# A change to a kernel

A Trainium2 kernel in raw Bass. Each change is traced through the code before it is run; then its result is given, and at the end why.

## The inputs

From the reference program:

~~~python
D_MODEL = 1024
BATCH = 1
SEQ = 512
DEPTH = 4
N_MIXERS = 3
EPS = 1e-6
CHUNK = 128
A_WIDTH = 2 * D_MODEL
A_GROUPS = 8
A_GROUP_DIM = A_WIDTH // A_GROUPS
HEAD_DIM = 128
B_HEADS = D_MODEL // HEAD_DIM
B_PATTERNS = ((128, 1), (512, 4), (2048, 16))
N_B_GROUPS = len(B_PATTERNS)
B_WIDTH = B_HEADS * HEAD_DIM
B_IN_WIDTH = 3 * N_B_GROUPS * B_WIDTH + B_WIDTH
ROPE_DIM = HEAD_DIM // 4
ROPE_THETA = 500000.0
POOL_SIZES = (2, 4, 8, 16)
N_POOL = len(POOL_SIZES)
C_WIDTH = 2 * D_MODEL
C_GROUP = C_WIDTH // N_POOL
N_A = (DEPTH + 2) // 3
N_B = (DEPTH + 1) // 3
N_C = DEPTH // 3
DEPTH_2 = 2
CHUNK_2 = 64
Q_BLOCK = 128
RMS_EPS = 1e-6
LN_EPS = 1e-5
ROPE_FRACTION = 4
DIFF_HEADS = D_MODEL // 256
DIFF_HEAD_DIM = 64
DIFF_WIDTH = DIFF_HEADS * 2 * DIFF_HEAD_DIM
CONV_CHANNELS = D_MODEL - DIFF_WIDTH
CONV_WIDTH = 31
SSM_CHANNELS = D_MODEL // 4
SSM_GROUP = 16
SSM_GROUPS = SSM_CHANNELS // SSM_GROUP
SSM_STATE = 64
DT_MIN = 1e-3
DT_MAX = 1e-1
MLA_V_DIM = 128
def setup_inputs(seed=0):
    out = dict(first_inputs(seed))
    for name, value in second_inputs(seed + 1).items():
        if name != "x":
            out[name + "_2"] = value
    return out
def setup_inputs(seed=0):
    import zlib
    import numpy as np
    out = dict(_drawn_inputs(seed))
    spreads = {}
    factors = {'b_q_gain': 4.858,
     'b_k_gain': 4.257,
     'l0_mix_post_2': 4.047,
     'l0_lambda_q1_2': 8.0,
     'l0_subln_2': 4.998,
     'l0_conv_ln_g_2': 5.233,
     'l0_conv_ln_b_2': 4.889,
     'l0_ffn_pre_2': 3.865,
     'l0_ffn_post_2': 5.583,
     'l1_mix_pre_2': 4.817,
     'l1_mix_post_2': 22.075,
     'l1_a_re_2': 64.0,
     'l1_a_im_2': 22.632,
     'l1_log_dt_2': 25.36,
     'l1_b_re_2': 29.488,
     'l1_b_im_2': 34.072,
     'l1_c_re_2': 29.472,
     'l1_c_im_2': 32.184,
     'l1_b_glu_2': 64.0,
     'l1_q_norm_2': 8.0,
     'l1_kv_norm_2': 6.965,
     'l1_ffn_pre_2': 14.516,
     'l1_ffn_post_2': 31.478}
    for name, (base, spread) in spreads.items():
        noise = np.random.default_rng([zlib.crc32(name.encode()), seed]).standard_normal(out[name].shape)
        drawn = base * np.exp(spread * noise) if base else spread * noise
        out[name] = __import__('jax').numpy.asarray(drawn.astype(out[name].dtype))
    for name, factor in factors.items():
        out[name] = (out[name] * factor).astype(out[name].dtype)
    return out
~~~

## The kernel

This version passes the check below. Parts that the changes do not touch are left out, as marked.

~~~python
import math
from contextlib import ExitStack
import numpy as np
import concourse.bass as bass
from concourse import mybir
from concourse.alu_op_type import AluOpType as ALU
ACT = mybir.ActivationFunctionType
AXIS = mybir.AxisListType
F32 = mybir.dt.float32
F32R = mybir.dt.float32r
I32 = mybir.dt.int32
P = 128
T = 512
D = 1024
KD = D // P
NBLK = T // P
# ... lines 17 to 30 left out
DIFF_HEADS, DIFF_DIM = 4, 64
CONV_TILES, CONV_WIDTH = 4, 31
SSM_TILES = 8
# ... lines 34 to 108 left out
def build(nc, stream, x_in, params_in, const_in, tables_in, ssm_in, x_out):
# ... lines 110 to 115 left out
    with ctx:
        x = sb("x", [P, KD, T])
        h_high = sb("h_high", [P, KD, T], F32R)
        h_low = sb("h_low", [P, KD, T], F32R)
        y_high = sb("y_high", [P, KD, T], F32R)
        y_low = sb("y_low", [P, KD, T], F32R)
# ... lines 122 to 126 left out
        table = sb("table", [P, 2176])
        root = sb("root", [P, T])
        rstd = sb("rstd", [P, T])
        full = sb("full", [P, 2, T])
        sq = sb("sq", [P, T])
        ssq = sb("ssq", [P, T])
# ... lines 133 to 138 left out
        ps = ctx.enter_context(nc.psum_tensor("ps", [P, 8, T], F32))
# ... lines 140 to 148 left out
        def par(name, i=0, n=1):
            return params[:, COLUMNS[name] + i:COLUMNS[name] + i + n]
# ... lines 151 to 163 left out
        y_high_done, y_low_done = sem("y_high_done"), sem("y_low_done")
# ... lines 165 to 196 left out
        o_e_done, o_lin, o_squared, o_sums, o_roots = sem("o_e_done"), sem("o_lin"), sem("o_squared"), sem("o_sums"), sem("o_roots")
        o_rstds, o_normed, o_n_high, o_n_low = sem("o_rstds"), sem("o_normed"), sem("o_n_high"), sem("o_n_low")
        o_rot, o_turned, o_cosed, o_roped = sem("o_rot"), sem("o_turned"), sem("o_cosed"), sem("o_roped")
        o_bu, o_ssm, o_cy, o_taken = sem("o_bu"), sem("o_ssm"), sem("o_cy"), sem("o_taken")
        o_z_high, o_z_low, o_sig, o_gated, o_small = sem("o_z_high"), sem("o_z_low"), sem("o_sig"), sem("o_gated"), sem("o_small")
# ... lines 202 to 219 left out
        def product(pe, u, bank, high, low, ready=None, tiles=KD, mid=None, begun=0):
# ... lines 221 to 296 left out
        def half_root(act, r, hf):
            nc.scalar.activation(norm_spare, con("eps"), ACT.Sqrt)
            act.wait_ge(norm_added, 2 * r + hf + 1)
            nc.scalar.activation(norm_roots[:, 2 * hf:2 * hf + 2], norm_sums_col[:, 2 * hf:2 * hf + 2], ACT.Sqrt,
                                 scale=1.0 / D, bias=con("eps")).then_inc(root_done, 1)
# ... lines 302 to 337 left out
        def low_of(dve, name, k):
            xk, gain, high, low = h_tile(name, k)
# ... lines 340 to 347 left out
        def half_low(dve, name, k, hf):
            xk, gain, high, low = h_tile(name, k)
# ... lines 350 to 360 left out
        def out_product(pe, o, first, y_base, tiles=KD, r=None, last=False, following=None):
# ... lines 362 to 379 left out
        def out_take(dve, o, first, target, fresh=False, r=None, classes=False, last=False, following=None):
            def body(loop, at):
                per = 4 if loop is not None else 0
                for j in range(4):
# ... lines 384 to 393 left out
                    elif classes:
                        ins = nc.vector.tensor_tensor(by_class(tile), by_class(tile), grouped(bank), ALU.add)
                    else:
                        ins = nc.vector.tensor_tensor(tile, tile, bank, ALU.add)
# ... lines 398 to 417 left out
        def a_tensor(pe, a, t, first, o, y_base, r, last=False, following=None):
# ... lines 419 to 464 left out
        def a_scalar(act, a, t, first, o, y_base, r, last=False, following=None):
# ... lines 466 to 498 left out
        def a_vector_part(dve, name, a, t, first, o, y_base, r, last=False, following=None):
# ... lines 500 to 522 left out
            for half in range(2):
                start = first + 16 + 24 * half
                with dve.Fori(0, 4) as i:
                    for j in range(2):
# ... lines 527 to 539 left out
                        bias = a_bs[:, bass.ds(i + 4 * half, 1)].to_broadcast([P, NBLK, P])
# ... lines 541 to 601 left out
        def b_tensor(pe, t, first, o, y_base, r, last=False, following=None):
# ... lines 603 to 637 left out
            for i in range(2):
# ... lines 639 to 644 left out
                for j, u in B_SLOTS:
                    unit = b_unit(first, i, j, u)
                    tile, s, tr, pv, kn = b_steps(j, u)
# ... lines 648 to 730 left out
        def b_scalar(act, first, o, y_base, r, last=False, following=None):
            norm_root(act, R_PRE["b"])
            for i in range(2):
                for n in range(len(B_TAIL) * i, 4 * B_PATTERNS):
                    split_high(act, Unit(first + n + AHEAD, i, B_HALF))
                for j, u in B_SLOTS:
                    unit = b_unit(first, i, j, u)
                    tile, s, tr, pv, kn = b_steps(j, u)
                    if b_split_unit(first, i, j, u) is not None:
                        split_high(act, b_split_unit(first, i, j, u) + AHEAD)
                    if unit is not None:
                        n = B_TILES * j + u
                        if j < BH:
# ... lines 744 to 752 left out
                            nc.scalar.activation(b_tile(j, u), ps[:, n % 2], ACT.Copy,
                                                 scale=gain).then_inc(b_gained, 1)
# ... lines 755 to 790 left out
        def b_vector(dve, first, o, y_base, r, last=False, following=None):
# ... lines 792 to 796 left out
            for i in range(2):
# ... lines 798 to 805 left out
                def gate(m):
# ... lines 807 to 813 left out
                def low(m):
                    n = BH * i + m
                    dve.wait_ge(y_high_done, y_base + n + 1)
                    nc.vector.tensor_tensor(y_low[:, n], full[:, m % 2], y_high[:, n].bitcast(F32),
                                            ALU.subtract).then_inc(y_low_done, 1)
# ... lines 819 to 825 left out
                for j, u in B_SLOTS:
                    unit = b_unit(first, i, j, u)
                    tile, s, tr, pv, kn = b_steps(j, u)
# ... lines 829 to 934 left out
        def tail_tensor(pe, name, o, first, y_base, tiles=KD, begun=0, banks=(6, 7, 6, 7)):
# ... lines 936 to 1004 left out
        def tail_scalar(act, name, o, first, target, split=0):
# ... lines 1006 to 1010 left out
            def square(q):
# ... lines 1012 to 1044 left out
        def tail_vector(dve, name, o, first, target, fresh, split=0, banks=(6, 7, 6, 7)):
# ... lines 1046 to 1058 left out
            def scale(k, hf):
# ... lines 1060 to 1070 left out
            def step(k, hf):
# ... lines 1072 to 1184 left out
        def c_scalar(act, first, o, y_base, r, following=None):
# ... lines 1186 to 1215 left out
        def c_vector(dve, first, o, y_base, following=None):
# ... lines 1217 to 1290 left out
        def f_tensor(pe, f, t, first, o, y_base, r, last=False):
# ... lines 1292 to 1315 left out
        def f_scalar(act, f, first, o, y_base, r, last=False):
# ... lines 1317 to 1340 left out
        def f_vector(dve, f, first, o, y_base, r, last=False):
# ... lines 1342 to 1378 left out
        E_END_SLOT, E_SUM_SLOT, E_HEAD_SLOT = (27, 35, 43, 47), (28, 36, 45, 48), (29, 37, 46, 49)
# ... lines 1380 to 1440 left out
        def e_tensor(pe, t, first, o, y_base, r, last=False):
# ... lines 1442 to 1457 left out
            for slot in range(E_SLOTS):
# ... lines 1459 to 1513 left out
                if s is not None:
# ... lines 1515 to 1526 left out
                    for c in range(2):
                        rows = slice(c * DIFF_DIM, (c + 1) * DIFF_DIM)
# ... lines 1529 to 1554 left out
                summed, norm = e_in(E_SUM_SLOT, slot), e_in(E_HEAD_SLOT, slot)
# ... lines 1556 to 1589 left out
        def e_scalar(act, first, o, y_base, r, last=False):
# ... lines 1591 to 1595 left out
            for slot in range(E_SLOTS):
# ... lines 1597 to 1612 left out
                summed, norm = e_in(E_SUM_SLOT, slot), e_in(E_HEAD_SLOT, slot)
                if tr is not None:
# ... lines 1615 to 1618 left out
                    nc.scalar.activation(e_wt[:, 0:width], ps[:, 6, 0:width], ACT.Copy).then_inc(e_wt_copied, 1)
                if s is not None:
# ... lines 1621 to 1623 left out
                    for c in range(2):
                        nc.scalar.activation(e_p[:, s % 2, c, 0:width], ps[:, 2 + 2 * (s % 2) + c, 0:width], ACT.Exp,
                                             bias=e_neg[:, s % 2, c:c + 1], scale=DIFF_DIM ** -0.5,
                                             accum_out=e_sum[:, h, b, c:c + 1]).then_inc(e_exp, 1)
                if end is not None:
# ... lines 1629 to 1631 left out
                    nc.scalar.activation(sq[:], ps[:, 7], ACT.Square).then_inc(e_o_copied, 1)
                    if end > 0:
                        act.wait_ge(e_y_full, E_Y_HEAD[end - 1] + 1)
                    nc.scalar.activation(e_osb, ps[:, 7], ACT.Copy).then_inc(e_o_copied, 1)
                if slot == E_NORM:
                    act.wait_ge(e_ln_rstd, 1)
                    nc.scalar.activation(e_lroot, e_larg, ACT.Sqrt, scale=1.0 / (CONV_TILES * P),
                                         bias=con("ln_eps")).then_inc(e_ln_root, 1)
# ... lines 1640 to 1644 left out
                if slot + 2 in E_DIAGONALS:
                    m, j0, j1 = E_DIAGONALS[slot + 2]
                    for j in range(j0, j1):
# ... lines 1648 to 1650 left out
                        nc.scalar.activation(e_diag[:, n % E_RING], ident, ACT.Copy,
                                             scale=par("dw_w", 31 * m + j)).then_inc(e_tapped, 1)
                if slot == 28:
                    act.wait_ge(e_added, E_PART)
                    nc.scalar.activation(e_acc[:, 2], ps[:, e_tap_bank(2)], ACT.Identity, bias=par("dw_b", 2)).then_inc(e_joined, 1)
                if slot == 41:
                    split_high(act, Unit(first + len(E_PLAN) + AHEAD))
                if slot == 45:
                    for m in range(CONV_TILES):
# ... lines 1660 to 1662 left out
                        nc.scalar.activation(e_prod[:, m % 2], e_acc[:, m], ACT.Square).then_inc(e_ln_squared, 1)
            for m in range(CONV_TILES):
                k = E_Y_CONV + m
                act.wait_ge(e_ln_scaled, m + 1)
                act.wait_ge(y_low_done, y_base + k - 1)
                nc.scalar.activation(full[:, k % 2], e_acc[:, m], ACT.Silu, scale=par("ln_g", m),
                                     bias=par("ln_b", m)).then_inc(e_y_full, 1)
                high(k)
            tail_scalar(act, "e", o, first + len(E_PLAN), e_yacc, split=1)
        def e_vector(dve, first, o, y_base, r, last=False):
            dve.wait_ge(table_loaded, 16 * (TABLED.index("e") + 1))
            def low(k):
                dve.wait_ge(y_high_done, y_base + k + 1)
                nc.vector.tensor_tensor(y_low[:, k], full[:, k % 2], y_high[:, k].bitcast(F32),
                                        ALU.subtract).then_inc(y_low_done, 1)
# ... lines 1678 to 1686 left out
            nc.vector.tensor_tensor(e_lsum[:, 0:1], e_lam[:, 1:2], e_lam[:, 0:1], ALU.subtract).then_inc(e_lam_done, 1)
            dve.wait_ge(e_lam_done, 3)
            nc.vector.tensor_scalar(e_neglam, e_lsum[:, 0:1], -LAM_INIT, None, op0=ALU.add).then_inc(e_lam_done, 1)
            for slot in range(E_SLOTS):
# ... lines 1691 to 1695 left out
                summed, norm, kept = e_in(E_SUM_SLOT, slot), e_in(E_HEAD_SLOT, slot), e_in(E_HEAD_SLOT, slot - 1)
# ... lines 1697 to 1712 left out
                if norm is not None:
                    dve.wait_ge(e_sub_root, norm + 1)
# ... lines 1715 to 1733 left out
                if n is not None:
# ... lines 1735 to 1738 left out
                    nc.vector.tensor_tensor(ssq[:], ps[:, n % 2], table[:, T:2 * T], ALU.mult).then_inc(e_turned, 1)
                    dve.wait_ge(e_turned, n + 1)
                    dve.wait_ge(e_cosed, n + 1)
                    nc.vector.tensor_tensor(e_qk[:, n], e_qk[:, n], ssq[:], ALU.add).then_inc(e_qk_done, 1)
# ... lines 1743 to 1808 left out
                if norm is not None:
                    k = E_Y_HEAD[norm]
                    dve.wait_ge(e_sub_spread, norm + 1)
                    dve.wait_ge(e_o_copied, 2 * norm + 2)
                    if k >= 2:
                        dve.wait_ge(y_low_done, y_base + k - 1)
                    nc.vector.scalar_tensor_tensor(out=full[:, k % 2], in0=e_osb, scalar=par("subln"),
                                                   in1=ps[:, e_sub_bank(norm)], op0=ALU.mult, op1=ALU.mult).then_inc(e_y_full, 1)
                if slot == 41:
                    split_low(dve, Unit(first + len(E_PLAN) + AHEAD))
            low(E_Y_HEAD[3])
            for m in range(CONV_TILES):
                low(E_Y_CONV + m)
            tail_vector(dve, "e", o, first + len(E_PLAN), e_yacc, True, split=1, banks=E_OUT_BANKS)
        def e_gpsimd(pool):
            pool.wait_ge(table_loaded, 16 * (TABLED.index("e") + 1))
            for slot in range(E_SLOTS):
                n = e_rot_tile(slot)
                if n is not None:
# ... lines 1828 to 1863 stand in the diff
        o_kn = view(0, MLA_HEADS, T)
        o_yacc = view(0, KD, T)
        o_v = view(3072, NBLK, O_WIDE)
# ... lines 1867 to 1869 left out
        o_us = view(9728, 2, T)
        o_e = view(10752, 2, 2, T)
        o_sg = o_e[:, 0]
        o_wt = work[:, 0:T]
        o_b = work[:, 512:1024].rearrange("p (g c s) -> p g c s", g=2, c=2)
        o_c = work[:, 1024:1536].rearrange("p (c j h) -> p c j h", c=2, j=SSM_TILES)
        o_tmp = work[:, 0:512]
        o_t = work[:, 1536:2048]
        o_ea = work[:, 2048:2304].rearrange("p (c j n) -> p c j n", c=2, j=SSM_TILES)
        o_eb = work[:, 1536:2048].rearrange("p (c j n) -> p c j n", c=2, j=SSM_TILES)
        o_made = view(5120, 5, 2, T)
        o_kept = nc.dram_tensor("o_turns", (SSM_TILES, P, 2 * T), F32, kind="Internal").ap()
        o_p = table[:, 2 * T:4 * T].rearrange("p (s t) -> p s t", s=2)
        o_a, o_s, o_w = root, rstd, ssq
        o_r = o_p[:, 0]
# ... lines 1885 to 1890 stand in the diff
        o_c8 = [view(12464 + 8 * n, 8) for n in range(10)]
        LN2_1, LN2_2 = 0.693359375, float(np.log(2.0)) - 0.693359375
        O_SOFT = 3
        O_STORED = 16 * (SSM_TILES - 2)
        O_EVENTS = o_events()
        TURN = 2 * np.pi
        TURN_1 = 6.28125
        TURN_2 = float(np.round((TURN - TURN_1) * 2 ** 18) / 2 ** 18)
        TURN_3 = TURN - TURN_1 - TURN_2
        ROUND = 1.5 * 2 ** 23
        def o_step(n):
            s, w, t, v = (m if 0 <= m < O_BLOCKS else None for m in (n, n - 1, n - 2, n - 3))
            end = v // NBLK if v is not None and v % NBLK == NBLK - 1 else None
            return s, w, t, v, end
# ... lines 1905 to 1911 stand in the diff
            return 7 if h < 2 or h % 2 else 0
        def o_score_bank(n):
            return 1 if n % 2 else 5
# ... lines 1915 to 1921 stand in the diff
                nc.tensor.matmul(bank, wh, h_low[:, k], start=False, stop=False)
                return nc.tensor.matmul(bank, wl, h_high[:, k], start=False, stop=stop)
# ... lines 1924 to 1926 left out
            for event, n in O_EVENTS:
                if event == "head":
                    head_tensor(pe, "f0", "o", first, (0, 1, 2, 3))
                if event == "u":
                    wait_lin(n)
                    product(pe, Unit(first + n), ps[:, o_bank(n)], h_high, h_low)
                if event == "bu":
                    if n == 0:
                        pe.wait_ge(o_us_scaled, 2)
                        pe.wait_ge(o_lin, 4)
                        pe.wait_ge(ssm_loaded, 16)
                    else:
                        pe.wait_ge(o_ssm, O_SSM * (n - 1) + O_BANKS)
                    rows = slice(32 * (n % 4), 32 * (n % 4) + 32)
                    for c in range(2):
                        mm = nc.tensor.matmul(ps[:, 2 + c], o_b[rows, n // 4, c], o_us[rows, n // 4], start=True,
                                              stop=True, tile_position=(32 * (n % 4), 0))
                    mm.then_inc(o_bu, 1)
                if event == "cy":
                    m = n
                    pe.wait_ge(o_ssm, O_SSM * (m + 1))
                    if m == 0:
                        pe.wait_ge(o_c_done, 6)
# ... lines 1950 to 1957 stand in the diff
                    pe.wait_ge(o_squared, 1 if n == 0 else 3)
                    tiles = (0,) if n == 0 else (1, 2)
# ... lines 1960 to 1964 left out
                if event == "norm":
# ... lines 1966 to 1996 left out
                if event == "uq":
# ... lines 1998 to 2008 left out
                    pe.wait_ge(o_lin, O_Q_LIN[n] + 3)
                    turn(n + 1, ps[:, o_turn_bank(n)], o_q[:, n % 2, 2])
                if event == "step":
                    s, w, tr, v, end = o_step(n)
                    if v is not None:
                        h, b = divmod(v, NBLK)
                        pe.wait_ge(o_wt_copied, v + 1)
                        if b == 0 and h > 0 and h != 2:
                            pe.wait_ge(y_low_done, y_base + O_Y_HEAD[max(h - 2, 0)] + 1)
# ... lines 2018 to 2031 left out
                    if s is not None:
                        h, b = divmod(s, NBLK)
                        q = o_q[:, h // 2 % 2]
                        pe.wait_ge(o_roped, h // 2 + 2)
# ... lines 2036 to 2042 stand in the diff
                        bank = ps[:, o_score_bank(s), 0:(b + 1) * P]
                        nc.tensor.matmul(bank, q[:, h % 2, b * P:(b + 1) * P], o_kn[:, h, 0:(b + 1) * P], start=True, stop=False)
                        nc.tensor.matmul(bank, q[rows, 2, b * P:(b + 1) * P], o_kr[rows, 0:(b + 1) * P], start=False,
                                         stop=True).then_inc(o_scores, 1)
# ... lines 2047 to 2053 stand in the diff
                        mm.then_inc(o_small if m < 1 else units_done, 1)
            tail_tensor(pe, "o", o, first + O_OUT, y_base)
        def o_scalar(act, first, o, y_base, r, last=False):
            def copy(target, lin_n, wait, width=T):
                act.wait_ge(*wait)
                nc.scalar.activation(target, ps[:, o_bank(lin_n), 0:width], ACT.Copy).then_inc(o_lin, 1)
            act.dma_start(work[:, 512:1536], ssm_in).then_inc(ssm_loaded, 16)
            lin_small = 0
            for event, n in O_EVENTS:
                if event == "head":
                    act.wait_ge(o_e_moved, O_STORED)
                    norm_root(act, R_PRE["o"])
                    for m in range(4):
# ... lines 2067 to 2073 left out
                        if m >= 2:
                            nc.scalar.activation(o_kn[:, m - 2], ps[:, o_bank(m)], ACT.Square).then_inc(o_squared, 1)
                        copy((o_us[:, 0], o_us[:, 1], o_lat[:, 0], o_lat[:, 1])[m], m, (units_done, u.count(1)))
                    split_high(act, Unit(first + 3 + AHEAD))
                if event == "u":
# ... lines 2079 to 2081 left out
                    if n == 4:
                        nc.scalar.activation(o_kn[:, n - 2], ps[:, o_bank(n)], ACT.Square).then_inc(o_squared, 1)
# ... lines 2084 to 2087 left out
                if event == "norm":
                    act.wait_ge(units_done, first + 6)
                    for m in range(3):
                        act.wait_ge(o_normed, m + 1)
                        nc.scalar.activation(h_high[:, (2, 0, 1)[m]], o_lat[:, m], ACT.Copy).then_inc(o_n_high, 1)
# ... lines 2093 to 2116 left out
                if event == "step":
                    s, w, tr, v, end = o_step(n)
                    if tr is not None:
# ... lines 2120 to 2123 left out
                        nc.scalar.activation(o_wt[:, 0:width], ps[:, 6, 0:width], ACT.Copy).then_inc(o_wt_copied, 1)
                    if end is not None:
                        act.wait_ge(o_pv, v + 1)
                        nc.scalar.activation(y_high[:, O_Y_HEAD[end]], ps[:, o_pv_bank(end)], ACT.Copy).then_inc(y_high_done, 1)
                    if w is not None:
# ... lines 2129 to 2131 left out
                        nc.scalar.activation(p, p, ACT.Copy, scale=o_inv[w % 2]).then_inc(o_scaled, 1)
                    if s is not None:
                        width = (s % NBLK + 1) * P
# ... lines 2135 to 2158 stand in the diff
            def step(ins):
                ins.then_inc(o_prep, 1)
                prepared[0] += 1
                dve.wait_ge(o_prep, prepared[0])
            def tt(out, a, b, op):
                step(nc.vector.tensor_tensor(out, a, b, op))
            def ts(out, a, s1, op0, s2=None, op1=None):
                if op1 is None:
                    step(nc.vector.tensor_scalar(out, a, s1, None, op0=op0))
                else:
                    step(nc.vector.tensor_scalar(out, a, s1, s2, op0=op0, op1=op1))
            def stt(out, a, s, b, op0, op1):
                step(nc.vector.scalar_tensor_tensor(out=out, in0=a, scalar=s, in1=b, op0=op0, op1=op1))
# ... lines 2172 to 2226 left out
        def o_vector(dve, first, o, y_base, r, last=False):
            def low(k, value):
                dve.wait_ge(y_high_done, y_base + k + 1)
                nc.vector.tensor_tensor(y_low[:, k], value, y_high[:, k].bitcast(F32), ALU.subtract).then_inc(y_low_done, 1)
            def rope(n, bank, tile):
                dve.wait_ge(o_rot, n + 1)
                nc.vector.tensor_tensor(o_t, bank, table[:, T:2 * T], ALU.mult).then_inc(o_turned, 1)
                nc.vector.tensor_tensor(tile, tile, table[:, 0:T], ALU.mult).then_inc(o_cosed, 1)
                dve.wait_ge(o_turned, n + 1)
                dve.wait_ge(o_cosed, n + 1)
                nc.vector.tensor_tensor(tile, tile, o_t, ALU.add).then_inc(o_roped, 1)
                dve.wait_ge(o_roped, n + 1)
            dve.wait_ge(table_loaded, 16 * (TABLED.index("o") + 1))
            def prepare_c():
# ... lines 2241 to 2243 left out
                w1, w2 = (o_w[:, 256 * c:256 * c + 256].rearrange("p (j h) -> p j h", j=SSM_TILES) for c in range(2))
                nc.vector.tensor_tensor(w1, o_c[:, 0], fi, ALU.mult).then_inc(o_c_done, 1)
                nc.vector.tensor_tensor(w2, o_c[:, 1], fi, ALU.mult).then_inc(o_c_done, 1)
                dve.wait_ge(o_c_done, 2)
                nc.vector.tensor_tensor(o_c[:, 0], o_c[:, 0], fr, ALU.mult).then_inc(o_c_done, 1)
                nc.vector.tensor_tensor(o_c[:, 1], o_c[:, 1], fr, ALU.mult).then_inc(o_c_done, 1)
                dve.wait_ge(o_c_done, 4)
                nc.vector.tensor_tensor(o_c[:, 0], o_c[:, 0], w2, ALU.subtract).then_inc(o_c_done, 1)
                nc.vector.scalar_tensor_tensor(out=o_c[:, 1], in0=o_c[:, 1], scalar=-1.0, in1=w1, op0=ALU.mult,
                                               op1=ALU.subtract).then_inc(o_c_done, 1)
                dve.wait_ge(o_c_done, 6)
            def op(j, out, a, b, op, wait):
                if O_SSM * j + wait > 0:
                    dve.wait_ge(o_ssm, O_SSM * j + wait)
                nc.vector.tensor_tensor(out, a, b, op).then_inc(o_ssm, 1)
            def state(start, end):
                for n in range(start, end):
# ... lines 2261 to 2266 stand in the diff
                        if j < 2:
                            dve.wait_ge(o_e_done, 2 * SSM_TILES)
                        else:
                            dve.wait_ge(o_e_moved, O_STORED + 16 * (j - 1))
                        op(j, o_a[:], cos, b_re, ALU.mult, 0)
                    if n == 1:
                        op(j, o_t, sin, b_im, ALU.mult, 0)
                    if n == 2:
                        op(j, o_a[:], o_a[:], o_t, ALU.add, 2)
                    if n == 3:
                        op(j, o_s[:], cos, b_im, ALU.mult, 0)
                    if n == 4:
                        op(j, o_t, sin, b_re, ALU.mult, 3)
                    if n == 5:
                        op(j, o_s[:], o_s[:], o_t, ALU.subtract, 5)
                    if n == 6:
                        nc.vector.tensor_tensor_scan(o_a[:], mag, o_a[:], 0.0, ALU.mult, ALU.add).then_inc(o_ssm, 1)
                    if n == 7:
# ... lines 2285 to 2301 stand in the diff
                    dve.wait_ge(o_scaled, n - 1)
                nc.vector.reciprocal(o_inv[n % 2], o_sum[n % 2]).then_inc(o_inverse, 1)
# ... lines 2304 to 2309 stand in the diff
                    dve.wait_ge(late_kept, S_NO["o"] + 1)
                    for m in range(2):
                        dve.wait_ge(o_lin, m + 1)
                        nc.vector.tensor_tensor(o_us[:, m], o_us[:, m], o_r, ALU.mult).then_inc(o_us_scaled, 1)
                    split_low(dve, Unit(first + 3 + AHEAD))
                if event == "u":
                    split_low(dve, Unit(first + n + AHEAD))
                if event == "state":
                    state(at, at + 2)
                    if step is not None:
                        inverse(step)
                        step = None
                    state(at + 2, n)
                    at = n
                    dve.wait_ge(o_ssm, at)
                    if n == 8:
                        prepare_c()
                if event == "sum":
                    dve.wait_ge(o_sums, n + 1)
# ... lines 2329 to 2332 left out
                if event == "norm":
                    dve.wait_ge(o_lin, 6)
                    nc.vector.tensor_tensor(o_kr, o_kr, o_r, ALU.mult).then_inc(o_us_scaled, 1)
                    def latent_low(m):
                        dve.wait_ge(o_n_high, m + 1)
                        nc.vector.tensor_tensor(h_low[:, (2, 0, 1)[m]], o_lat[:, m], h_high[:, (2, 0, 1)[m]].bitcast(F32),
                                                ALU.subtract).then_inc(o_n_low, 1)
                    for m in range(3):
                        dve.wait_ge(o_spread, 1 if m == 0 else 2)
                        gain = par("kv_norm") if m == 0 else par("q_norm", m - 1)
# ... lines 2343 to 2346 left out
                            latent_low(m - 1)
                    latent_low(2)
                    rope(0, ps[:, 7], o_kr)
# ... lines 2350 to 2356 stand in the diff
                    if step is not None:
                        inverse(step)
                    step = s
# ... lines 2360 to 2370 left out
                    if end is not None:
                        low(O_Y_HEAD[end], ps[:, o_pv_bank(end)])
                if event == "take":
# ... lines 2374 to 2391 stand in the diff
            def tt(out, a, b, op):
                nc.gpsimd.tensor_tensor(out, a, b, op).then_inc(o_small_done, 1)
# ... lines 2394 to 2397 left out
            for tab, size, power in ((o_eb, EB, 0), (o_ea, EA, 5)):
# ... lines 2399 to 2403 left out
                while n < size:
                    shape = [P, SSM_TILES, n]
                    cos = o_cos[:, 8 * power:8 * power + 8].unsqueeze(2).to_broadcast(shape)
                    sin = o_sin[:, 8 * power:8 * power + 8].unsqueeze(2).to_broadcast(shape)
# ... lines 2408 to 2417 left out
            for j in range(SSM_TILES):
# ... lines 2419 to 2426 left out
                for out, first, second, op in ((e_cos, (a_cos, b_cos_), (a_sin, b_sin_), ALU.subtract),
# ... lines 2428 to 2431 left out
                    pool.wait_ge(o_e_done, 2 * j + (1 if op == ALU.subtract else 2))
                if j >= 2:
                    pool.dma_start(o_kept[j], target.rearrange("p c t -> p (c t)")).then_inc(o_e_moved, 16)
        def o_gpsimd(pool):
            for j in range(2, SSM_TILES):
                pool.wait_ge(o_e_moved, O_STORED + 16 * (j - 2))
                pool.wait_ge(o_ssm, O_SSM * (j - 1))
# ... lines 2439 to 2458 left out
        def _(act):
# ... lines 2460 to 2463 left out
            if TABLED:
                act.dma_start(table[:], tables_in[TABLE_OF[TABLED[0]]]).then_inc(table_loaded, 16)
# ... lines 2466 to 2473 left out
            for n, name in enumerate(names):
# ... lines 2475 to 2489 left out
                if name in TABLED[:-1]:
                    act.dma_start(table[:], tables_in[TABLE_OF[TABLED[TABLED.index(name) + 1]]]).then_inc(table_loaded, 16)
# ... lines 2492 to 2580 left out
def stream_e(w_in, w_out):
    def conv(m):
        return [unit_rows(w_in, 12 + m), unit_rows(w_in, 16 + m)]
    def head(h):
# ... lines 2585 to 2596 left out
def stream_o(w_in, w_uq, w_ukv, w_glu, w_out):
    u, cq, ckv, kr = w_in[:, :256], w_in[:, 256:512], w_in[:, 512:640], w_in[:, 640:704]
    units = [unit_rows(u, 0), unit_rows(u, 1), unit_rows(ckv, 0), unit_rows(cq, 0), unit_rows(cq, 1),
             unit_rows(np.concatenate([kr, kr], axis=1), 0)]
    kv = w_ukv.reshape(P, MLA_HEADS, 2, P)
    for part in range(2):
        n = np.zeros((P, UNIT), np.float32)
# ... lines 2604 to 2606 left out
    for g in range(MLA_HEADS // 2):
        n = np.zeros((P, 2, T), np.float32)
        for k in range(2):
            n[:, k, :2 * P] = q[k, :, 2 * g:2 * g + 2, :P].reshape(P, -1)
            n[:, k, 2 * P:3 * P] = q[k, :, 2 * g:2 * g + 2, P:].reshape(P, -1)
        units.append(n.reshape(P, UNIT))
# ... lines 2613 to 2619 stand in the diff
    u = np.zeros((P, UNIT), np.float32)
    u[:, :k * P] = w[:, m * P:(m + 1) * P].reshape(k, P, P).transpose(1, 0, 2).reshape(P, k * P)
    return u
# ... lines 2623 to 2625 left out
def stream_a(w_in, w_out):
    wu, wv, wz = w_in[:, :A_WIDTH], w_in[:, A_WIDTH:2 * A_WIDTH], w_in[:, 2 * A_WIDTH:]
    units = [unit_wide(wv, 2 * kk, T * c) for c in range(4) for kk in range(4)]
    for half in range(2):
        for m in range(8 * half, 8 * half + 8):
            units += [unit_rows(wu, m), unit_rows(wz, m)]
        units += [unit_rows(w_out[half * D:(half + 1) * D], m) for m in range(KD)]
    return units
def columns(v):
    return np.asarray(v).reshape(-1, P).T
def rotary_table(half, block, theta, order=None):
# ... lines 2637 to 2642 left out
    for b in range(0, P, block):
        for h in range(2):
            rows = slice(b + h * half, b + (h + 1) * half)
# ... lines 2646 to 2658 left out
    return np.where(np.concatenate(blocks, axis=1), 0.0, MASKED).astype(np.float32)
# ... lines 2660 to 2678 left out
def lay_out(v):
# ... lines 2680 to 2705 left out
    rows = [v[f"l0_lambda_{n}_2"] for n in ("q1", "k1", "q2", "k2")]
    put("lambda", np.broadcast_to(np.concatenate(rows)[None], (P, 4 * DIFF_DIM)))
    tables = np.zeros((5, P, 2176), np.float32)
    for j, at in ((0, 0), (1, 2)):
# ... lines 2710 to 2736 left out
~~~

## The check

Each version is built for the chip and then run in the instruction-level simulator with its race detector on. The run must end, and the outputs must be finite and agree with the reference within bounds. A version can fail by a data race, a semaphore race, a deadlock, NaN or inf, wrong values, a read of memory that it has not written, or a refusal by the build. The simulator fills memory that was never written with NaN and refuses most reads of bytes that still belong to an earlier tile.

## Change 1, to the kernel above

~~~diff
--- before.py
+++ after.py
@@ -1828,36 +1828,42 @@
                     pool.wait_ge(e_rot, n + 1)
                     pool.wait_ge(e_taken, 3)
                     nc.gpsimd.tensor_tensor(e_qk[:, n], e_qk[:, n], table[:, 0:T], ALU.mult).then_inc(e_cosed, 1)
-        O_SSM, O_BANKS, O_PER_STEP = 12, 5, 4
+        O_SSM, O_BANKS, O_PER_STEP = 14, 5, 4
         O_STEPS = NBLK * MLA_HEADS + 3
         def o_events():
-            out = [("head", 0), ("bu", 0), ("state", 8), ("u", 4), ("bu", 1), ("state", 12), ("sum", 0),
-                   ("cy", 0), ("state", 20), ("u", 5), ("bu", 2), ("state", 24), ("cy", 1), ("sum", 1), ("norm", 0),
-                   ("state", 32), ("kn", 0), ("v", 0), ("bu", 3), ("uq", 0), ("state", 36), ("uq", 1), ("cy", 2)]
-            at, next_bu, next_cy, taken = 3 * O_SSM, 4, 3, 0
+            out = [("head", 0), ("bu", 0), ("state", 8), ("u", 4), ("bu", 1), ("state", 14), ("u", 5), ("sum", 0), ("sum", 1),
+                   ("cy", 0), ("state", 22), ("norm", 0), ("bu", 2), ("state", 28), ("kn", 0), ("cy", 1), ("v", 0),
+                   ("state", 36), ("uq", 0), ("bu", 3)]
+            at, settled, next_bu, next_cy, taken = 36, 36, 4, 2, 0
+            gelu = []
             for n in range(O_STEPS):
                 out += [("step", n)]
-                if next_bu < SSM_TILES and at >= O_SSM * (next_bu - 1) + O_BANKS:
+                if gelu and n > 2 * NBLK:
+                    out += [gelu.pop(0)]
+                if next_bu < SSM_TILES and settled >= O_SSM * (next_bu - 1) + O_BANKS:
                     out += [("bu", next_bu)]
                     next_bu += 1
-                if next_cy < SSM_TILES and at >= O_SSM * (next_cy + 1):
+                if next_cy < SSM_TILES and settled >= O_SSM * (next_cy + 1):
                     out += [("cy", next_cy)]
                     next_cy += 1
                     if next_cy % 4 == 0:
                         out += [("take", taken)]
+                        gelu += [("square", taken), ("tanh", taken), ("z", taken)] + ([("glu", 0), ("gate", 0)] if taken == 1 else [])
                         taken += 1
+                settled = at
                 if n > 0 and at < O_SSM * SSM_TILES:
                     at = min(at + O_PER_STEP, O_SSM * SSM_TILES)
                     out += [("state", at)]
+                if n == 1:
+                    out += [("uq", 1)]
                 if n == 2 * NBLK - 1:
                     out += [("uq", 2)]
-                if n == O_BLOCKS:
-                    out += [("gelu", 0)]
-            return out[:-1] + [("glu", 0), out[-1], ("gate", 0)]
+            assert not gelu and out[-1] == ("step", O_STEPS - 1) or out[-2] == ("step", O_STEPS - 1), out
+            return out
         O_IN, O_KN, O_VN, O_UQ, O_GLU, O_OUT = 0, 6, 7, 8, 11, 12
         O_BLOCKS = NBLK * MLA_HEADS
         O_WIDE = MLA_HEADS * P
-        O_Y_HEAD, O_Y_SSM = (0, 1, 2, 3, 4, 5), 6
+        O_Y_HEAD, O_Y_SSM = (0, 1, 2, 3, 4, 7), 5
         O_Q_LIN = (20, 23, 26)
         POWERS, EA, EB = 9, 16, 32
         assert 2 ** POWERS == T and EA * EB == T
@@ -1885,6 +1891,9 @@
         o_col = table[:, 4 * T:4 * T + 24]
         o_max = o_col[:, 0:1]
         o_neg, o_sum, o_inv = ([o_col[:, 2 * n + q:2 * n + q + 1] for q in range(2)] for n in range(1, 4))
+        o_half_b = table[:, 4 * T + 24:4 * T + 26]
+        o_cube = [table[:, m * T:(m + 1) * T] for m in range(2)]
+        o_x = ((full[:, 0], full[:, 1]), (sq[:], ssq[:]))
         o_roots2, o_rstds2 = ([o_col[:, 8 + 8 * n + 4 * q:12 + 8 * n + 4 * q] for q in range(2)] for n in range(2))
         o_mag, o_f, o_sin, o_cos = small[:, 0:8], small[:, 8:24], small[:, 24:96], small[:, 96:168]
         o_x72, o_k72 = view(12320, 72), view(12392, 72)
@@ -1905,7 +1914,7 @@
         def o_bank(n):
             if 2 <= n <= 3:
                 return n
-            return n % 2 if n < O_Q_LIN[2] else 0
+            return n % 2 if n < O_Q_LIN[1] else 0
         def o_turn_bank(n):
             return o_bank(O_Q_LIN[n] + 3) if n < 2 else 0
         def o_pv_bank(h):
@@ -1915,7 +1924,7 @@
         def o_tensor(pe, t, first, o, y_base, r, last=False):
             def wait_lin(n):
                 if n >= 2:
-                    pe.wait_ge(o_lin, n - 1 if n < O_Q_LIN[2] else n)
+                    pe.wait_ge(o_lin, n - 1 if n < O_Q_LIN[1] else n)
             def three(bank, slot, cols, k, start, stop):
                 wh, wl = w_high[:, slot, cols:cols + P], w_low[:, slot, cols:cols + P]
                 nc.tensor.matmul(bank, wh, h_high[:, k], start=start, stop=False)
@@ -1950,8 +1959,8 @@
                     if m == 4:
                         pe.wait_ge(o_taken, 1)
                     out = ps[32 * (m % 4):32 * (m % 4) + 32, 4]
-                    for c, product_of in enumerate((full[:, 0], full[:, 1], sq[:], o_w[:])):
-                        mm = nc.tensor.matmul(out, o_c[:, c // 2, m], product_of, start=c == 0, stop=c == 3,
+                    for c in range(2):
+                        mm = nc.tensor.matmul(out, o_c[:, c, m], o_x[m % 2][c], start=c == 0, stop=c == 1,
                                               tile_position=(0, 32 * (m % 4)))
                     mm.then_inc(o_cy, 1)
                 if event == "sum":
@@ -2036,7 +2045,7 @@
                         if s == 0:
                             pe.wait_ge(o_normed, 3)
                         elif s == 1:
-                            pe.wait_ge(o_lin, O_Q_LIN[2])
+                            pe.wait_ge(o_lin, O_Q_LIN[1])
                         else:
                             pe.wait_ge(o_exp, s - 1)
                         rows = slice(64 * (h % 2), 64 * (h % 2) + 64)
@@ -2047,7 +2056,8 @@
                 if event == "glu":
                     u = Unit(first + O_GLU)
                     pe.wait_ge(weights_low, u.count(1))
-                    pe.wait_ge(o_z_low, 2)
+                    pe.wait_ge(o_z_low, 6)
+                    pe.wait_ge(o_ssm, O_SSM * SSM_TILES)
                     for m in range(2):
                         for k in range(2):
                             mm = three(ps[:, 2 + m], u.slot, k * 256 + m * P, 3 + k, k == 0, k == 1)
@@ -2135,24 +2145,27 @@
                         act.wait_ge(o_soft, O_SOFT * (s + 1))
                         nc.scalar.activation(o_p[:, s % 2, 0:width], ps[:, o_score_bank(s), 0:width], ACT.Exp,
                                              bias=o_neg[s % 2], scale=192 ** -0.5, accum_out=o_sum[s % 2]).then_inc(o_exp, 1)
-                if event == "gelu":
-                    for m in range(2):
-                        act.wait_ge(o_taken, m + 1)
-                        nc.scalar.activation(o_us[:, m], o_us[:, m], ACT.Gelu_apprx_tanh).then_inc(o_z_high, 1)
-                    for m in range(2):
-                        act.wait_ge(o_z_high, m + 1)
-                        nc.scalar.activation(h_high[:, 3 + m], o_us[:, m], ACT.Copy).then_inc(o_z_high, 1)
+                if event == "square":
+                    act.wait_ge(o_taken, n + 1)
+                    nc.scalar.activation(o_cube[n], o_us[:, n], ACT.Square, scale=math.sqrt(0.044715)).then_inc(o_z_high, 1)
+                if event == "tanh":
+                    act.wait_ge(o_z_low, 3 * n + 1)
+                    nc.scalar.activation(o_cube[n], o_cube[n], ACT.Tanh, scale=math.sqrt(2 / math.pi)).then_inc(o_z_high, 1)
+                if event == "z":
+                    act.wait_ge(o_z_low, 3 * n + 2)
+                    nc.scalar.activation(h_high[:, 3 + n], o_us[:, n], ACT.Copy, scale=0.5).then_inc(o_z_high, 1)
                 if event == "glu":
                     u = Unit(first + O_GLU)
                     split_high(act, u + AHEAD)
                     act.wait_ge(units_done, u.count(1))
                     act.wait_ge(o_ssm, O_SSM * SSM_TILES)
                     for m in range(2):
-                        nc.scalar.activation(o_sg[:, m], ps[:, 2 + m], ACT.Sigmoid, bias=par("glu_b", m)).then_inc(o_sig, 1)
+                        nc.scalar.activation(o_sg[:, m], ps[:, 2 + m], ACT.Tanh, bias=o_half_b[:, m:m + 1],
+                                             scale=0.5).then_inc(o_sig, 1)
                 if event == "gate":
                     for m in range(2):
                         act.wait_ge(o_gated, m + 1)
-                        nc.scalar.activation(y_high[:, O_Y_SSM + m], full[:, m], ACT.Copy).then_inc(y_high_done, 1)
+                        nc.scalar.activation(y_high[:, O_Y_SSM + m], full[:, m], ACT.Copy, scale=0.25).then_inc(y_high_done, 1)
             tail_scalar(act, "o", o, first + O_OUT, o_yacc)
         prepared = [0]
         def o_prepare(dve, part):
@@ -2261,6 +2274,7 @@
                     j, n = divmod(n, O_SSM)
                     cos, sin = o_e[:, j % 2, 0], o_e[:, j % 2, 1]
                     b_re, b_im = ps[:, 2], ps[:, 3]
+                    x_re, x_im = o_x[j % 2]
                     mag = o_mag[:, j:j + 1].to_broadcast([P, T])
                     if n == 0:
                         dve.wait_ge(o_bu, j + 1)
@@ -2285,17 +2299,19 @@
                         dve.wait_ge(o_ssm, O_SSM * j + 6)
                         nc.vector.tensor_tensor_scan(o_s[:], mag, o_s[:], 0.0, ALU.mult, ALU.add).then_inc(o_ssm, 1)
                     if n == 8:
-                        if j > 0:
-                            dve.wait_ge(o_cy, j)
-                        op(j, full[:, 0], cos, o_a[:], ALU.mult, 7)
+                        if j > 1:
+                            dve.wait_ge(o_cy, j - 1)
+                        op(j, x_re, cos, o_a[:], ALU.mult, 7)
                     if n == 9:
-                        dve.wait_ge(o_ssm, O_SSM * j + 8)
-                        nc.vector.scalar_tensor_tensor(out=full[:, 1], in0=sin, scalar=-1.0, in1=o_s[:], op0=ALU.mult,
-                                                       op1=ALU.mult).then_inc(o_ssm, 1)
+                        op(j, o_t, sin, o_s[:], ALU.mult, 8)
                     if n == 10:
-                        op(j, sq[:], sin, o_a[:], ALU.mult, 8)
+                        op(j, x_re, x_re, o_t, ALU.subtract, 10)
                     if n == 11:
-                        op(j, o_w[:], cos, o_s[:], ALU.mult, 8)
+                        op(j, x_im, cos, o_s[:], ALU.mult, 8)
+                    if n == 12:
+                        op(j, o_t, sin, o_a[:], ALU.mult, 11)
+                    if n == 13:
+                        op(j, x_im, x_im, o_t, ALU.add, 13)
             def inverse(n):
                 dve.wait_ge(o_exp, n + 1)
                 if n >= 2:
@@ -2304,6 +2320,7 @@
             at, step = 0, None
             for event, n in O_EVENTS:
                 if event == "head":
+                    nc.vector.tensor_scalar(o_half_b, par("glu_b", 0, 2), 0.5, None, op0=ALU.mult)
                     norm_rstd(dve, R_PRE["o"])
                     for m in range(2):
                         split_low(dve, Unit(first + m + 1 + AHEAD))
@@ -2350,7 +2367,7 @@
                 if event in ("kn", "v", "uq", "glu"):
                     split_low(dve, Unit(first + {"kn": O_KN, "v": O_VN, "uq": O_UQ, "glu": O_GLU}[event] + n + AHEAD))
                 if event == "uq":
-                    assert at % O_SSM not in (2, 5)
+                    assert at % O_SSM not in (2, 5, 10, 13)
                     rope(n + 1, ps[:, o_turn_bank(n)], o_q[:, n % 2, 2])
                 if event == "step":
                     s, w, tr, v, end = o_step(n)
@@ -2374,18 +2391,31 @@
                     dve.wait_ge(o_cy, 4 * n + 4)
                     nc.vector.scalar_tensor_tensor(out=o_us[:, n], in0=o_us[:, n], scalar=par("d_skip", n), in1=ps[:, 4],
                                                    op0=ALU.mult, op1=ALU.add).then_inc(o_taken, 1)
-                if event == "gelu":
-                    for m in range(2):
-                        dve.wait_ge(o_z_high, m + 3)
-                        nc.vector.tensor_tensor(h_low[:, 3 + m], o_us[:, m], h_high[:, 3 + m].bitcast(F32),
-                                                ALU.subtract).then_inc(o_z_low, 1)
+                if event == "square":
+                    dve.wait_ge(o_z_high, 3 * n + 1)
+                    nc.vector.scalar_tensor_tensor(out=o_cube[n], in0=o_cube[n], scalar=1.0, in1=o_us[:, n], op0=ALU.add,
+                                                   op1=ALU.mult).then_inc(o_z_low, 1)
+                if event == "tanh":
+                    dve.wait_ge(o_z_high, 3 * n + 2)
+                    nc.vector.scalar_tensor_tensor(out=o_us[:, n], in0=o_cube[n], scalar=1.0, in1=o_us[:, n], op0=ALU.add,
+                                                   op1=ALU.mult).then_inc(o_z_low, 1)
+                if event == "z":
+                    dve.wait_ge(o_z_high, 3 * n + 3)
+                    nc.vector.scalar_tensor_tensor(out=h_low[:, 3 + n], in0=o_us[:, n], scalar=0.5,
+                                                   in1=h_high[:, 3 + n].bitcast(F32), op0=ALU.mult,
+                                                   op1=ALU.subtract).then_inc(o_z_low, 1)
                 if event == "gate":
                     for m in range(2):
                         dve.wait_ge(o_sig, m + 1)
                         dve.wait_ge(o_cy, SSM_TILES)
-                        nc.vector.tensor_tensor(full[:, m], o_us[:, m], o_sg[:, m], ALU.mult).then_inc(o_gated, 1)
+                        nc.vector.scalar_tensor_tensor(out=full[:, m], in0=o_sg[:, m], scalar=1.0, in1=o_us[:, m], op0=ALU.add,
+                                                       op1=ALU.mult).then_inc(o_gated, 1)
                     for m in range(2):
-                        low(O_Y_SSM + m, full[:, m])
+                        k = O_Y_SSM + m
+                        dve.wait_ge(y_high_done, y_base + k + 1)
+                        nc.vector.scalar_tensor_tensor(out=y_low[:, k], in0=full[:, m], scalar=0.25,
+                                                       in1=y_high[:, k].bitcast(F32), op0=ALU.mult,
+                                                       op1=ALU.subtract).then_inc(y_low_done, 1)
             tail_vector(dve, "o", o, first + O_OUT, o_yacc, True)
         def o_tables(pool):
             done = [0]
@@ -2613,7 +2643,7 @@
     glu = np.zeros((P, UNIT), np.float32)
     glu[:, :512] = w_glu.reshape(2, P, 256).transpose(1, 0, 2).reshape(P, 512)
     units.append(glu)
-    rows = np.concatenate([w_out[256:], w_out[:256]])
+    rows = np.concatenate([w_out[256:896], w_out[:256], w_out[896:]])
     return units + [unit_rows(rows, m) for m in range(KD)]
 def unit_rows(w, m):
     k = w.shape[0] // P
~~~

### Trace

1. Hunks in order.
- Constants and `o_events`: `O_SSM` 12→14, a new schedule with `settled` and a `gelu` list, `O_Y_HEAD` = (0,1,2,3,4,7), `O_Y_SSM` = 5.
- New views: `o_half_b` (table columns 2072:2074), `o_cube` (table 0:1024), `o_x` (`full` halves, `sq`/`ssq`).
- `o_bank`, `wait_lin` and the step wait: threshold `O_Q_LIN[2]`→`O_Q_LIN[1]`.
- `cy`: two matmuls in place of four, bank 4.
- `glu` on PE: waits `o_z_low` 6 and `o_ssm` 112.
- ACT: `square`/`tanh`/`z`, Tanh for the sigmoid, gate copy scaled by 0.25.
- DVE state: 14 operations per tile, write guard `o_cy` j-1.
- DVE: `o_half_b` written at head, widened assert at `uq`, new gelu and gate arithmetic.
- Host: output rows reordered.

2. Schedule by hand. `O_Y_HEAD` has six entries and the head rows of `w_out` number 768, so MLA_HEADS = 6, `O_BLOCKS` = 24, `O_STEPS` = 27, and the last step is 26. From `at` = 36, the state emitted in step n reaches 36+4n, so 112 is reached at n=19. The check in step n uses `settled`, which is the `at` reached in step n-2.
- n=4: cy 2 (44≥42). n=5: bu 4 (48≥47). n=7: cy 3 (56≥56), take 0, state 64, uq 2.
- n=9: square 0, bu 5 (64≥61). n=10: tanh 0. n=11: z 0, cy 4 (72≥70).
- n=12: bu 6 (76≥75). n=14: cy 5. n=16: bu 7 (92≥89). n=18: cy 6 (100≥98).
- n=20: `settled` is 108, so no cy 7. n=21: 112, so cy 7 and take 1. The list becomes square 1, tanh 1, z 1, glu, gate.
- Pops: n=22 square, 23 tanh, 24 z, 25 glu, 26 gate.
The list therefore ends ("step",26), ("gate",0). The first half of the assert is false, but `or out[-2] == ("step", O_STEPS - 1)` is true, so building the list raises nothing.

3. Asserts at `uq`: `at` is 36, 40 and 64, whose remainders mod 14 are 8, 12 and 8. None is in (2,5,10,13).

4. Do the state operations find their inputs? Tile 4 starts at operation 56, inside state 60 (n=6), after bu 4 at n=5. Tile 5 starts at 70, inside state 72 (n=9), after bu 5 in the same step and ahead of it. Tile 6 starts at 84 and its first operation runs in state 88 (n=13), after bu 6. Tile 7 starts at 98, inside state 100 (n=16), after bu 7. No cycle arises there.

5. Are the double buffers guarded? x of tile j reuses the buffer of tile j-2, and `dve.wait_ge(o_cy, j - 1)` covers cy j-2. For j=2, `o_cy` 1 comes from cy 0. For j=7 the write is operation 106 in state 108 (n=18), needing six cys, and cy 5 came at n=14. In `prepare_c`, `o_w` holds w1 and w2 in `ssq`; DVE waits `o_c_done` 6 before tile 1 writes it. Temporaries: n=12 rewrites `o_t` after waiting 11, which is past the subtract at n=10. n=13 waits 13. Both reads are ordered.

6. Arithmetic. x_re = cos·a − sin·s and x_im = cos·s + sin·a. The old four products paired c//2 with these same terms, so two matmuls give the same sum. Gelu: Square with scale √0.044715, then (q+1)·x, Tanh with √(2/π), then (t+1)·x = 2·gelu, halved into `h_high` and `h_low`. Gate: (tanh(v/2 + b/2)+1)·2gelu = 4·gelu·sigmoid, times 0.25. These agree.

7. `o_cube[0]` overwrites rotary columns. The last rope is uq 2 after step 7 on DVE. ACT's square 0 follows its step 9 Exp, which waits `o_soft` for s=9, produced later in DVE's stream than the rope. That closes it.

8. `o_half_b` is written at head by an instruction with no increment. ACT reads it after `o_ssm` 112, whose increments come from later DVE instructions. The Trainium skill (PSUM page) calls the VectorE queue strict FIFO. How a detector treats an unsignalled write is not printed, so a small doubt stays.

9. Row order: `w_out[256:896]` is five heads (tiles 0-4), `w_out[:256]` gives tiles 5 and 6, and `w_out[896:]` is head 5 at tile 7. This matches the new indices.

10. Does `y_high_done` still count in index order? `low(k, value)` waits `y_high_done >= y_base + k + 1`, so tile 7 needs all eight copies. ACT's stream: heads 0 to 4 end at v=3,7,11,15,19, in steps 6,10,14,18,22, bringing the count to `y_base`+5. Head 5 ends at v=23, step 26: ACT copies `y_high[:, 7]`, count `y_base`+6. The next ACT event is gate, with `act.wait_ge(o_gated, m + 1)` before the copies of tiles 5 and 6.

11. DVE in step 26: `if end is not None: low(O_Y_HEAD[end], ps[:, o_pv_bank(end)])` is `low(7, ...)`, waiting for `y_base`+8. The count stands at `y_base`+6. The missing two come from ACT's gate copies, which need `o_gated`. The only printed increments of `o_gated` are in DVE's gate event, after step 26 in the same list. DVE waits for ACT and ACT waits for DVE. Before the change tile 5 needed `y_base`+6 and the gate tiles came afterwards, so no cycle existed.

12. Could another engine supply the increments? The printed increments of `y_high_done` in this layer are ACT's head copies and gate copies; earlier layers are folded into `y_base`. Moving gate before step 26 would need cy 7 at n=20 or earlier, and step 2 gives `settled` = 108 there. PE cannot free either engine: its `tail_tensor` follows the list.

13. Remaining place: glu on PE waits `o_z_low` 6. Take 0 and take 1 together produce three each, all before glu in DVE order. ACT writes `o_sg` after `o_ssm` 112, so this is not a second cycle.

14. Weighing: the cycle in steps 10 and 11 occurs on every schedule, since each engine runs its list in order. The unsignalled `o_half_b` write is met earlier but is only a doubt and is ordered by FIFO. The forecast is a deadlock at the last head's low part against the gate.

Verdict before the run: it deadlocks (chance of passing: 4 in 100).

### Result

The version deadlocked.

~~~text
DeadlockException: Deadlock detected!
simulate(): machine quiescent with 27 timeline(s) still parked — deadlock:
  core 0 I-19552: parked on SemWait { wait: SyncWait { sync_type: semaphore, id: 131, ant_name: Some("y_low_done"), wait_mode: sem_ge_imm, wait_value: Some(92), wait_reg: None }, receive_overhead_ns: 29 }
  core 0 I-21548: parked on SemWait { wait: SyncWait { sync_type: semaphore, id: 118, ant_name: Some("norm_squared"), wait_mode: sem_ge_imm, wait_value: Some(82), wait_reg: None }, receive_overhead_ns: 35 }
  core 0 I-21634: parked on SemWait { wait: SyncWait { sync_type: semaphore, id: 115, ant_name: Some("weights_low"), wait_mode: sem_ge_reg, wait_value: None, wait_reg: Some("SP_tmp_60") }, receive_overhead_ns: 0 }
[cut]
~~~

## Trying a fix

Step 11 found it. The cut message parks a wait on y_low_done at 92, likely the output product after the list; norm_squared 82 and weights_low look like followers. A repair must issue gate before step 26, which keeps head 5 at tile 7.

~~~diff
--- before.py
+++ after.py
@@ -1838,7 +1838,7 @@
             gelu = []
             for n in range(O_STEPS):
-                out += [("step", n)]
                 if gelu and n > 2 * NBLK:
                     out += [gelu.pop(0)]
+                out += [("step", n)]
                 if next_bu < SSM_TILES and settled >= O_SSM * (next_bu - 1) + O_BANKS:
                     out += [("bu", next_bu)]
~~~

Gate now precedes step 26 on every engine, so tiles 5 and 6 bring y_high_done to y_base+7 and head 5 to y_base+8. Square 0 moves ahead of step 9, but the step 8 Exp already waits for DVE work after the last rope. Glu moves ahead of step 25, after z. Left are the unsignalled o_half_b write and left-out guards of bank 7 in the tail, so a pass is likely but not sure. Chance of passing: 76 in 100.

The patched version passed the check.

The run confirms that issuing gate before step 26 ends the hang. None of the three printed parks is one of the cycle's two waits, so the cycle is read from the code and borne out by this run. The run does not test the moved square, tanh, z and glu events singly, and the patched version was not run on a chip. It cures the fault and undoes no line of the change.

"A repair must issue gate before step 26" is too strong: the old tile numbers and row order would also break the cycle (not run). The followers, and the Exp's wait through `o_soft`, rest on left-out lines. The assert's `or out[-2]` still admits the failing order and needs mending.

## Why change 1 failed

The deciding rule is in the code: a counting wait for tile k needs k + 1 copies, whichever tiles they are, so the copies must be issued in tile order. In the kernel before the change, the last head was tile 5 and the gate tiles were 6 and 7, so the count followed the event order. A chip would hang too (not run), since, by the printed lines, each of the two engines waits for increments that only the other issues.

The trace in hindsight. The forecast was right. Steps 2, 10 and 11 decided it, and they hold.

Step 12 is too narrow. Its bound, `cy` 7 at n=20 or earlier, assumes that each pop follows its step. The patched version keeps `cy` 7 at n=21 and pops before the step, and gate then comes ahead of step 26.

Step 7 rested partly on left-out lines, since DVE's `o_soft` increments are not printed.

Step 8's doubt was about the unsignalled `o_half_b` write. The patched version keeps that write and the simulator accepted it, which says nothing about a chip.

To carry over. When output tiles are renumbered under a counting semaphore waited on as base + k + 1, generate the event list by hand and check that the copies are issued in tile order, and that none of the first k + 1 copies needs work which the engine that waits for tile k issues only after that wait. Read an `or` in a schedule assert as permission for the order it names.
